# A change to a kernel

A Trainium2 kernel in raw Bass. Each change is traced through the code before it is run; then its result is given, and at the end why.

## The inputs

From the reference program:

~~~python
D_MODEL = 1024
BATCH = 1
SEQ = 512
DEPTH = 1
N_HEADS = 8
HEAD_DIM = D_MODEL // (2 * N_HEADS)
V_DIM = 2 * HEAD_DIM
ATT_QK_WIDTH = N_HEADS * 2 * HEAD_DIM
ATT_V_WIDTH = N_HEADS * V_DIM
ROPE_DIM = HEAD_DIM // 4
ROPE_THETA = 500000.0
Q_BLOCK = 128
POOL_WINDOWS = (2, 4, 8, 16)
N_POOL_GROUPS = 4
POOL_GROUP_IN = 128
POOL_WIDTH = N_POOL_GROUPS * POOL_GROUP_IN
POOL_GROUP_OUT = D_MODEL // N_POOL_GROUPS
N_BRANCHES = 2
D_FF = 4 * D_MODEL
IN_WIDTH = 2 * ATT_QK_WIDTH + ATT_V_WIDTH + POOL_WIDTH + N_BRANCHES * D_MODEL
RMS_EPS = 1e-6
SB_HEADS = 8
SB_HEAD_DIM = 64
SB_WIDTH = SB_HEADS * SB_HEAD_DIM
CONV_WIDTH = D_MODEL // 2
CONV_K = 3
MEM_LEN = 256
MEM_HEADS = 4
MEM_HEAD_DIM = D_MODEL // MEM_HEADS
FFN_HIDDEN = -(-8 * D_MODEL // (3 * 256)) * 256
EPS = 1e-6
IN_SPLITS = (SB_WIDTH, SB_WIDTH, SB_WIDTH, CONV_WIDTH, CONV_WIDTH, CONV_WIDTH, D_MODEL, D_MODEL)
IN_WIDTH_2 = sum(IN_SPLITS)
_drawn_inputs = setup_inputs
def setup_inputs(seed=0):
    out = dict(first_inputs(seed))
    for name, value in second_inputs(seed + 1).items():
        if name != "x":
            out[name + "_2"] = value
    return out
def setup_inputs(seed=0):
    import zlib
    import numpy as np
    out = dict(_drawn_inputs(seed))
    spreads = {}
    factors = {'lam_k1': 3.373,
     'lam_q2': 3.578,
     'subln_g': 5.017,
     'norm_mem_q_2': 8.0,
     'norm_mem_kv_2': 7.405,
     'norm_ffn_2': 8.0}
    for name, (base, spread) in spreads.items():
        noise = np.random.default_rng([zlib.crc32(name.encode()), seed]).standard_normal(out[name].shape)
        drawn = base * np.exp(spread * noise) if base else spread * noise
        out[name] = __import__('jax').numpy.asarray(drawn.astype(out[name].dtype))
    for name, factor in factors.items():
        out[name] = (out[name] * factor).astype(out[name].dtype)
    return out
~~~

## The kernel

This version passes the check below. Parts that the changes do not touch are left out, as marked.

~~~python
import math
from contextlib import ExitStack
import numpy as np
import concourse.bass as bass
from concourse import mybir
F32 = mybir.dt.float32
F32R = mybir.dt.float32r
I32 = mybir.dt.int32
ALU = mybir.AluOpType
ACT = mybir.ActivationFunctionType
AX = mybir.AxisListType.X
P = 128
S = 512
D = 1024
EPS = 1e-6
HEAD = 64
# ... lines 17 to 34 left out
ROT = slice(48, 80)
NRAW, NW = 3, 3
ON_POOL = ()
TABLES = {ACT.Exp: ("exp_and_others", "natural_log_exp_and_others"), ACT.Tanh: ("exp_and_others",),
          ACT.Ln: ("natural_log_exp_and_others",), ACT.Sigmoid: ("sigmoid_and_others",), ACT.Sin: ("trig_and_small",),
# ... lines 40 to 43 left out
HEADS_A = [(NAMES_A[word[0]], int(word[1])) for word in ORDER_A.split()]
FIRST_A, WAIT_A, PACE_A, BACKLOG = 6, 2, 7 / 3, 6
SPARE = -1
FREED_BY = {2: 0, 3: 1, 4: 2, 5: 3, 7: 4}
GROUPS = ((0, 1), (2,), (3,))
# ... lines 49 to 55 stand in the diff
CLOSING_A = (("pv_a", 6), ("sq_a", 7), ("sq_lo", 8), ("ss_a", 9), ("rs_a", 10), ("op_a", 11))
CLOSING_LAST = (("pv_a", 6), ("sq_a", 7), ("ss_a", 8), ("rs_a", 9), ("op_a", 10))
WARM = 11
HALVED = 4
def plan():
    u = [("va0", 0, 512), ("va", (0, 0), 512)]
    u += [("va", (h, kp), 1024) for h in range(2) for kp in range(4) if (h, kp) != (0, 0)]
    for kind, i in HEADS_A:
# ... lines 64 to 70 left out
    u += [("vb", (0, kp), 1024) for kp in range(4)]
# ... lines 72 to 79 left out
    u += [("vm", (0, kp), 1024) for kp in range(4)]
    u += [("qm", n, 1024) for n in range(8)]
    u += [("vm", (1, kp), 1024) for kp in range(4)]
# ... lines 83 to 88 left out
class Order:
# ... lines 90 to 92 left out
        self.clock, self.jobs = 0, {}
# ... lines 94 to 117 left out
    def later(self, n, *step, first=False):
        at = self.jobs.setdefault(self.clock + n, [])
        at.insert(0 if first else len(at), step)
# ... lines 121 to 190 left out
    def build(self):
# ... lines 192 to 213 left out
        for k in range(9):
            at = between.setdefault((1 + k // 4, k % 4), [])
# ... lines 216 to 261 left out
        for n, (kind, i) in enumerate(HEADS_A):
# ... lines 263 to 309 left out
    def close_a(self):
# ... lines 311 to 324 left out
        for n in range(8):
            step = ("residual", "wo", n)
            if n < 3:
                self.put("part", self.unit_of[step], self.turn_of.get(step, SPARE), 6, 8)
# ... lines 329 to 344 left out
    def mlp(self):
# ... lines 346 to 352 left out
            self.down(q)
            for f in range(16 + 8 * q, 24 + 8 * q):
                self.up(f)
                self.put("up", f)
# ... lines 357 to 369 stand in the diff
        between = {(0, 3): [("norm2",)]}
        for k in range(9):
            at = between.setdefault((1 + k // 4, k % 4), [])
            if k < 8:
                at.append(("xn_mul", k))
            if k > 0:
                at.append(("xn_lo", k - 1))
        between[2, 3].append(("cols", "mix"))
        self.v_gemm("vb", 0, 4, between)
        for m in range(4):
            self.later((1, 1, 3, 3)[m], "vev", "vb", 0, m)
        self.later(4, "norm2b")
        for k in range(8):
            self.later(8 + 3 * k, "scale_x", k)
        self.put("mask_b")
        evac = {"qb": ("qk_b", 0), "kb": ("qk_b", 1), "ub": ("conv_u",), "gc": ("conv_g",), "gb": ("conv_y",)}
        for name, p in PAIRS_B:
            step = (evac[name][0], p, *evac[name][1:])
            self.gemm(name, p, step)
            self.later(0, *step)
            if (name, p) == ("kb", 0):
                self.attention_b(self.clock + 2)
            elif name == "gc":
                self.later(1, "taps", p)
            elif name == "gb":
                self.later(1, "conv_split", p)
        def gates(n):
            for w in range(2):
                self.gemm(("sa", "sb")[w], n, ("gate_b", n, w))
                self.later(0, "gate_b", n, w)
# ... lines 400 to 519 left out
    def tally(self, *kinds, each=1, but=()):
        n, at = 0, {}
# ... lines 522 to 526 left out
    def before(self, *kinds):
        prev, at = None, {}
# ... lines 529 to 533 left out
def program(nc, a, out):
    order = Order()
    steps, units, unit_of, turn_of, freed_by = order.steps, order.units, order.unit_of, order.turn_of, order.freed_by
    tally, before = order.tally, order.before
    unit_at = {u: n for n, u in enumerate((name, i) for name, i, _ in units)}
    ctx = ExitStack()
    with ctx:
        def sb(name, shape, dt=F32):
            return ctx.enter_context(nc.sbuf_tensor(name, shape, dt))
        def pb(name, shape):
            return ctx.enter_context(nc.psum_tensor(name, shape, F32))
        def sem(name):
            return ctx.enter_context(nc.semaphore(name))
# ... lines 547 to 550 left out
        T = sb("T", [P, 8, S])
# ... lines 552 to 556 left out
        QK = sb("QK", [P, 2, 8, S], F32R)
        QKh, QKl = QK[:, 0, :, :], QK[:, 1, :, :]
        WTh, WTl = sb("WTh", [P, 4, S], F32R), sb("WTl", [P, 4, S], F32R)
        ID = sb("ID", [P, P])
        ONE = sb("ONE", [P, P], F32R)
        MSK = sb("MSK", [P, S])
# ... lines 563 to 566 left out
        SC = pb("SC", [P, 2, S])
        TP = pb("TP", [P, 2, S])
# ... lines 569 to 589 left out
        SCm = SC[:, :, :].rearrange("p a (b m) -> p (a b) m", b=2)
        zbuf = [(MGh, MGl), (Vh, Vl)]
        merged = [(QKh, QKl, k) for k in range(4)] + [(Vh, Vl, k) for k in range(4)]
# ... lines 593 to 607 left out
        def columns_of(i):
            return slice(2 * P, 3 * P) if i == 0 else slice(0, (i + 1) * P)
        def weight_of(s, c):
            t = group_of(s)
            return T[:, (3 + t % 3, 6 + t % 2)[c], columns_of(s % 4)]
        def w_tile(v):
            name, i, c = units[v]
            if name == "f2" and i >= HALVED:
                at = slice((i - HALVED) * c, (i - HALVED + 1) * c)
                return LASTh[:, at], LASTl[:, at]
            return WH[:, v % NW, 0:c], WL[:, v % NW, 0:c]
        def gain(c, k):
# ... lines 620 to 627 stand in the diff
            return SC[:, 1, :] if name == "attn" else M[:, :]
        def cols_bank(name):
            return TP[:, 1, :] if name == "attn" else M[:, :]
        def pm(h, m):
# ... lines 632 to 645 left out
        d_gain, d_id, d_lam, d_f, d_pos, d_mask, d_cnt, d_mem, d_out = (sem(f"d_{n}") for n in (
            "gain", "id", "lam", "f", "pos", "mask", "cnt", "mem", "out"))
# ... lines 648 to 680 left out
        v_bank, v_hi, v_lo = sem("v_bank"), sem("v_hi"), sem("v_lo")
        VEV = tally("vev")
# ... lines 683 to 724 left out
        sb_done, sb_masked, sb_fail, sb_win = sem("sb_done"), sem("sb_masked"), sem("sb_fail"), sem("sb_win")
        SB = tally("scores_b", each=2)
        wb_all, wb_done = sem("wb_all"), sem("wb_done")
        WB = tally("weights_b")
        tb_done, wtb_hi, wtb_lo = sem("tb_done"), sem("wtb_hi"), sem("wtb_lo")
        TB = tally("turn_b", each=2)
# ... lines 731 to 752 left out
        block = ctx.enter_context(nc.Block())
        @block.sync
        def _(e):
            cst = a["cst"]
            for step in steps:
# ... lines 758 to 773 left out
                elif kind == "consts":
                    e.dma_start(ID[:, :], cst[:, K_ID:K_ID + P]).then_inc(d_id, 16)
# ... lines 776 to 778 left out
                    e.dma_start(MSK[:, :], cst[:, K_MA:K_MA + S]).then_inc(d_mask, 16)
# ... lines 780 to 809 left out
                        sl = slot(2 * p + j // 2, j % 2)
                        e.dma_start(QK[ROT, :, sl, :].bitcast(F32), T[32 * j:32 * j + 32, 1:3, :]).then_inc(d_rout, 16)
                elif kind == "mask_b":
                    e.wait_ge(sa_max, 2 * SA["scores_a", 7, 3])
# ... lines 814 to 820 stand in the diff
                    e.wait_ge(out_done, OUT[step])
                    e.dma_start(out[n][:, hs], X[:, n, hs]).then_inc(d_out, 16)
            e.wait_ge(d_out, 16 * 16)
        @block.tensor
        def _(e):
            def mm(dst, st, mv, start=False, stop=False):
                return e.matmul(dst, st, mv, start=start, stop=stop, skip_group_check=True)
            def moving(name, i, k):
# ... lines 829 to 832 left out
                if name == "dn":
                    hi, lo = zbuf[i // 8 % 2]
                    return hi[:, k, :], lo[:, k, :]
                if name in ("f0", "f1", "f2"):
                    hi, lo = zbuf[int(name[1]) % 2]
                    return hi[:, k, :], lo[:, k, :]
                if name == "mx":
                    hi, lo, j = merged[k]
                    return hi[:, j, :], lo[:, j, :]
# ... lines 842 to 870 left out
            def g_bank(g):
                if g < 2:
                    e.wait_ge(v_lo, VEV["vev", "va", 0, g])
# ... lines 874 to 877 left out
            def m_bank(step):
                last = M_BEFORE[step]
                if last is None:
                    e.wait_ge(v_lo, VEV["vev", "va", 0, 3])
# ... lines 882 to 885 left out
            def chunks(u, g, k0, k1):
                name, i, width = units[u]
                dst = SC[:, 0, :] if g == SPARE else G[:, g % 2, 0:MEM] if name == "km" else G[:, g % 2, :]
# ... lines 889 to 894 left out
                for k in range(k0, k1):
                    c = slice(k * P, (k + 1) * P)
                    wh, wl = WH[:, u % NW, c], WL[:, u % NW, c]
                    hi, lo = moving(name, i, k)
# ... lines 899 to 901 left out
                    mm(dst, wh, hi, start=(k == 0))
                    if first:
                        e.wait_ge(*first[1])
                    mm(dst, wh, lo)
# ... lines 906 to 908 left out
                    t = mm(dst, wl, hi, stop=last)
                    if last:
                        t.then_inc(unit_done, 1)
            v_banks = {("va", 0): (G[:, 0, :], G[:, 1, :], O[:, :], M[:, :]),
                       ("va", 1): (SC[:, 0, :], SC[:, 1, :], TP[:, 0, :], TP[:, 1, :]),
                       ("vb", 0): (SC[:, 0, :], SC[:, 1, :], TP[:, 0, :], TP[:, 1, :]),
                       ("vm", 0): (TP[:, 0, :], TP[:, 1, :]), ("vm", 1): (O[:, :], M[:, :])}
            n = SA["scores_a", 7, 3]
            v_free = {("va", 1, 0): (lam_exp, 1), ("va", 1, 1): (ms_done, NRM["norm", "attn"]),
# ... lines 918 to 924 stand in the diff
            def pv_heads(bank, weights, v_of, vcol):
                c = slice(vcol * P, (vcol + 1) * P)
                wth, wtl = weights
                for j in range(4):
                    v = v_of(j)
                    mm(bank[:, j * P:S], Vh[:, v, c], wth[:, j, j * P:S], start=(j == 0))
                    mm(bank[:, j * P:S], Vh[:, v, c], wtl[:, j, j * P:S])
                    t = mm(bank[:, j * P:S], Vl[:, v, c], wth[:, j, j * P:S], stop=(j == 3))
                return t
            for step in steps:
                kind, arg = step[0], step[1:]
                if kind == "ones":
                    e.wait_ge(ones_set, 1)
                    for _ in range(WARM):
                        e.matmul(SC[:, 0, 0:P], ONEF, ONEF, start=True, stop=True)
                elif kind == "v_first":
# ... lines 941 to 945 left out
                    for m in range(4):
                        mm(banks[m], MGh[:, 0, m * P:(m + 1) * P], wh, start=True)
                    e.wait_ge(*lo_of[u])
                    for m in range(4):
                        mm(banks[m], MGh[:, 0, m * P:(m + 1) * P], wl)
                    e.wait_ge(x_lo, 1)
                    for m in range(4):
                        t = mm(banks[m], MGl[:, 0, m * P:(m + 1) * P], wh)
                    t.then_inc(unit_done, 1)
                elif kind == "mm":
                    u, g, part = arg
                    n = units[u][2] // P
                    chunks(u, g, 4 * part, min(n, 4) if part == 0 else n)
# ... lines 959 to 983 left out
                elif kind == "vmm":
                    u, m = arg
                    name, at, width = units[u]
# ... lines 987 to 993 left out
                    for kk, k in enumerate(ks):
                        c = slice(m * P, (m + 1) * P)
                        if name == "vm":
                            hi, lo = WTmh[:, k, c], WTml[:, k, c]
                        else:
                            hi, lo = MGh[:, k, c], MGl[:, k, c]
# ... lines 1000 to 1016 left out
                elif kind == "lam":
                    e.wait_ge(lam_prod, 1)
                    e.matmul(SC[:, 0, 0:2], ONEF[0:HEAD, :], LP, start=True, stop=True).then_inc(lam_sum, 1)
                elif kind == "norm":
# ... lines 1021 to 1023 left out
                    if ("acc_hi", arg[0]) in SQH:
# ... lines 1025 to 1027 left out
                        mm(M[:, :], ONE[:, :], SQl, stop=True).then_inc(sum_done, 1)
# ... lines 1029 to 1048 left out
                elif kind == "wp":
# ... lines 1050 to 1063 left out
                    mm(M[:, :], wl, MGh[:, 7, :], stop=True).then_inc(wp_first if j == 0 else unit_done, 1)
                elif kind == "scores_a":
                    h, i = arg
                    n = (i + 1) * P
                    sq_, sk_ = slot(h, 0), slot(h, 1)
                    qs = slice(i * P, (i + 1) * P)
# ... lines 1070 to 1072 left out
                    for part in range(3):
                        for c in range(2):
                            r = slice(c * HEAD, (c + 1) * HEAD)
                            q, k = ((QKh, QKh), (QKh, QKl), (QKl, QKh))[part]
                            if part == 0 and (h, i) == (0, 0):
                                e.wait_ge(v_lo, VEV["vev", "va", 1, c])
                            elif part == 0 and i != 1:
                                e.wait_ge(sa_max, 2 * SA[step] - 3 + c)
                            t = mm(SC[:, c, columns_of(i)], q[r, sq_, qs], k[r, sk_, 0:n], start=(part == 0), stop=(part == 2))
                            if part == 2:
                                t.then_inc(sa_done, 1)
                elif kind == "turn_a":
                    h, i = arg
                    src = weight_of(4 * h + i, 0)
                    if h == 0 and i < 2:
                        e.wait_ge(v_lo, VEV["vev", "va", 1, 2 + i])
# ... lines 1089 to 1093 left out
                    for j in range(i + 1):
                        t = e.transpose(TP[:, i % 2, j * P:(j + 1) * P], src[:, j * P:(j + 1) * P], ID[:, :])
                    t.then_inc(turned, 1)
                elif kind == "pv_a":
                    h = arg[0]
                    if h in (0, 4):
                        e.wait_ge(v_lo, VEV["vev", "va", h // 4, 3])
# ... lines 1101 to 1104 left out
                elif kind == "ss_a":
                    h = arg[0]
                    m_bank(step)
                    if h < 7:
                        e.wait_ge(oq_hi, OQH["sq_a", h])
                        mm(M[:, :], ONE[:, :], MGh[:, h, :], start=True)
                        e.wait_ge(oq_lo, OQH["sq_a", h])
                        mm(M[:, :], ONE[:, :], MGl[:, h, :], stop=True).then_inc(ss_done, 1)
                    else:
# ... lines 1114 to 1149 stand in the diff
                    for c, bank in enumerate((O, M)):
                        if p > 0:
                            e.wait_ge(ob_lo, 2 * p - 1 + c)
                        elif c == 0:
                            e.wait_ge(v_lo, VEV["vev", "vb", 0, 3])
# ... lines 1155 to 1157 left out
                        e.wait_ge(wtb_lo, 8 * p + 7 + c)
                        pv_heads(bank, turned_of(c), lambda j: j, p).then_inc(pvb_done, 1)
                elif kind == "scores_m":
                    h = arg[0]
                    for m in range(4):
                        dst = SC[:, m // 2, (m % 2) * MEM:(m % 2 + 1) * MEM]
                        if m % 2 == 0:
                            if h == 0:
                                e.wait_ge(sb_win, 16)
                            else:
                                e.wait_ge(sm_exp, 4 * h - 2 + m)
                        for kk in range(2):
                            c = 2 * h + kk
                            qs = slice(m * P, (m + 1) * P)
                            if m == 0:
                                e.wait_ge(km_hi, c + 1)
                                e.wait_ge(qm_hi, QM["qm", c])
                            mm(dst, MGh[:, c, qs], QMh[:, c, :], start=(kk == 0))
                            if m == 0:
                                e.wait_ge(g_empty, EMPTY["km", c])
                            mm(dst, MGh[:, c, qs], QMl[:, c, :])
                            if m == 0:
                                e.wait_ge(qm_lo, QM["qm", c])
                            t = mm(dst, MGl[:, c, qs], QMh[:, c, :], stop=(kk == 1))
                        t.then_inc(sm_done, 1)
                elif kind == "turn_m":
                    h = arg[0]
                    e.wait_ge(sm_done2, 4 * (h + 1))
                    for mb in range(2):
                        if h == 0:
                            e.wait_ge(v_lo, VEV["vev", "vm", 0, mb])
                        else:
                            e.wait_ge(tm_lo, 2 * (h - 1) + mb + 1)
                        for m in range(4):
                            t = e.transpose(TP[:, mb, m * P:(m + 1) * P], pm(h, m)[:, mb * P:(mb + 1) * P], ID[:, :])
                        t.then_inc(tm_done, 1)
                elif kind == "pv_m":
                    h = arg[0]
                    for dd in range(2):
# ... lines 1197 to 1202 left out
                        elif h == 2:
                            e.wait_ge(v_lo, VEV["vev", "vm", 1, dd])
                        else:
                            e.wait_ge(om_lo, 2 * (h - 1) + dd + 1)
                        for mb in range(2):
# ... lines 1208 to 1210 left out
                            e.wait_ge(v_lo, VEV["vev", "vm", col // S, mb])
# ... lines 1212 to 1217 left out
        def _(e):
# ... lines 1219 to 1223 left out
            def hi(dst, src, scale=1.0):
                return e.activation(dst, src, ACT.Copy, scale=scale)
            def root(ms, r, n):
# ... lines 1227 to 1230 left out
                e.activation(r, r, ACT.Exp, scale=-0.5).then_inc(r_exp, 1)
            x_of = {"mlp": "wo", "mq": "mx", "ffn": "om", "fin": "f2"}
            for step in steps:
# ... lines 1234 to 1314 left out
                elif kind == "lam":
                    table(ACT.Exp)
                    e.wait_ge(lam_sum, 1)
                    e.activation(LE, SC[:, 0, 0:2], ACT.Exp).then_inc(lam_exp, 1)
                elif kind == "vev":
# ... lines 1320 to 1334 left out
                    hi(Vh[:, v, :], src, 1.0 if name == "vm" else RC[:, m:m + 1]).then_inc(v_hi, 1)
# ... lines 1336 to 1340 left out
                elif kind == "sines":
# ... lines 1342 to 1345 left out
                    e.activation(SIN, A0, ACT.Sin, scale=SGN).then_inc(sin_done, 1)
                elif kind == "qk":
# ... lines 1348 to 1351 left out
                    hi(QKh[:, slot(h, w), :], G[:, turn_of[step] % 2, :], HEAD ** -0.5 if w == 0 else 1.0).then_inc(qk_hi, 1)
# ... lines 1353 to 1356 left out
                elif kind == "gate":
# ... lines 1358 to 1369 left out
                    e.activation(gate_of(h, w), G[:, turn_of[step] % 2, :], ACT.Tanh, scale=0.5).then_inc(g_moved, 1)
# ... lines 1371 to 1433 left out
                elif kind == "rs_a":
# ... lines 1435 to 1443 left out
                    e.activation(rs, rs, ACT.Exp, scale=-0.5).then_inc(rs_done, 1)
# ... lines 1445 to 1458 left out
                        else:
                            e.wait_ge(unit_done, {0: unit("wo", 7), 2: unit("dn", 7), 3: unit("dn", 15)}[q])
                    e.wait_ge(z_done, UP[step])
                    hi(zbuf[q % 2][0][:, c, :], T[:, 5 + 2 * (f % 2), :]).then_inc(z_hi, 1)
# ... lines 1463 to 1469 stand in the diff
                elif kind == "conv_u":
                    p = arg[0]
                    if p == 0:
                        e.wait_ge(xn_lo, 16)
# ... lines 1474 to 1481 left out
                        e.wait_ge(cy_lo, p)
                    hi(F[:, 1, :], F[:, 0, :], conv_tap(p, 2)).then_inc(c_first, 1)
                elif kind == "conv_split":
                    p = arg[0]
# ... lines 1486 to 1512 stand in the diff
                        r = slice(c * HEAD, (c + 1) * HEAD)
                        e.wait_ge(pvb_done, 2 * p + 1 + c)
                        hi(MGh[r, p, :], bank[r, :]).then_inc(ob_hi, 1)
                elif kind == "gate_b":
                    n, w = arg
                    table(ACT.Sigmoid)
# ... lines 1519 to 1525 left out
                    e.activation(sgb[n % 2][w], G[:, turn_of[step] % 2, :], ACT.Sigmoid).then_inc(g_moved, 1)
# ... lines 1527 to 1560 left out
                elif kind == "turn_m":
# ... lines 1562 to 1564 left out
                    for mb in range(2):
                        e.wait_ge(tm_done, 2 * h + mb + 1)
                        hi(Vh[:, 2 * (h % 2) + mb, :], TP[:, mb, :]).then_inc(tm_hi, 1)
# ... lines 1568 to 1597 left out
        def _(e):
            for step in steps:
# ... lines 1600 to 1606 left out
                elif kind == "sq" and arg[1] > 0:
# ... lines 1608 to 1611 left out
                    e.tensor_tensor(acc, acc, sqs[arg[1] % 2], ALU.add).then_inc(acc_done, 1)
# ... lines 1613 to 1618 left out
                elif kind == "sq_half" and arg[0] < 7:
# ... lines 1620 to 1626 left out
                    e.tensor_tensor(F[:, 0, hs], F[:, 0, hs], F[:, 1 + n % 2, hs], ALU.add).then_inc(fh_acc, 1)
        @block.vector
        def _(e):
            def lo(dst, src, hi, scale=None):
                if scale is None:
                    return e.tensor_tensor(dst, src, hi.bitcast(F32), ALU.subtract)
                return e.scalar_tensor_tensor(dst, src, scale, hi.bitcast(F32), ALU.mult, ALU.subtract)
            n_root = [0]
            def refine(ms, r, tmp):
# ... lines 1636 to 1641 left out
                e.scalar_tensor_tensor(r, tmp, 1.5, r, ALU.add, ALU.mult).then_inc(r_done, 1)
            n_win = 0
            for step in steps:
                kind, arg = step[0], step[1:]
                if kind == "split" and lo_of[arg[0]][0] is w_lo_dve:
# ... lines 1647 to 1650 left out
                    lo(wl, RAW[:, v % NRAW, 0:c], wh).then_inc(w_lo_dve, 1)
# ... lines 1652 to 1657 left out
                elif kind == "x_first_lo":
                    e.wait_ge(x_first, 1)
                    lo(MGl[:, 0, :], X[:, 0, :], MGh[:, 0, :], gain(G_ATTN, 0)).then_inc(x_lo, 1)
                elif kind == "xsplit":
                    st, k = arg
                    e.wait_ge(x_hi, XSH[step])
                    h_, l_ = (MGh, MGl) if st in (0, 2) else (XGh, XGl)
                    lo(l_[:, k, :], X[:, k, :], h_[:, k, :], gain(GAINS[st], k)).then_inc(x_lo, 1)
# ... lines 1666 to 1681 left out
                elif kind == "x_lo":
                    k = arg[0]
                    e.wait_ge(xn_hi, k + 1)
                    lo(XGl[:, k, :], X[:, k, :], XGh[:, k, :]).then_inc(xn_lo, 1)
# ... lines 1686 to 1693 left out
                elif kind == "xn_lo":
                    k = arg[0]
                    e.wait_ge(xn_hi, 9 + k)
                    lo(XGl[:, k, :], F[:, k % 2, :], XGh[:, k, :]).then_inc(xn_lo, 1)
                elif kind == "sq_lo":
                    h = arg[0]
                    e.wait_ge(oq_hi, OQH["sq_a", h])
                    lo(MGl[:, h, :], head_of(h), MGh[:, h, :]).then_inc(oq_lo, 1)
                elif kind == "acc_lo":
                    e.wait_ge(sq_hi, SQH["acc_hi", arg[0]])
                    lo(SQl, STAT[arg[0]][0], SQh).then_inc(sq_lo, 1)
                elif kind == "norm":
# ... lines 1706 to 1711 left out
                    e.tensor_scalar(ms, norm_bank(arg[0])[:, 0:n], 1.0 / D, EPS, ALU.mult, ALU.add).then_inc(ms_done, 1)
                    refine(ms, r, tmp)
                elif kind == "norm_half":
                    hs = slice(arg[0] * MEM, (arg[0] + 1) * MEM)
                    e.wait_ge(sum_done, SUM[step])
                    e.tensor_scalar(T[:, 6, hs], M[:, hs], 1.0 / D, EPS, ALU.mult, ALU.add).then_inc(ms_done, 1)
                    refine(T[:, 6, hs], RB[:, hs], T[:, 7, hs])
                elif kind == "norm2":
                    e.wait_ge(z_hi, UP["up", 31])
                    e.wait_ge(sum_done, SUM[step] - 1)
                    e.tensor_scalar(T[:, 6, :], M[:, :], EPS / D, EPS * EPS, ALU.mult, ALU.add).then_inc(n2_step, 1)
                    e.wait_ge(sum_done, SUM[step])
                    e.wait_ge(n2_step, 1)
                    e.scalar_tensor_tensor(T[:, 4, :], O[:, :], 1.0 / D, T[:, 6, :], ALU.mult, ALU.add).then_inc(ms_done, 1)
# ... lines 1726 to 1733 left out
                elif kind == "lam_prod":
                    e.wait_ge(d_lam, 16)
                    e.tensor_tensor(LP, SM[0:HEAD, 8:12:2], SM[0:HEAD, 9:12:2], ALU.mult).then_inc(lam_prod, 1)
# ... lines 1737 to 1740 left out
                elif kind == "vev":
# ... lines 1742 to 1747 left out
                    e.wait_ge(v_hi, VEV[step])
                    lo(Vl[:, v, :], src, Vh[:, v, :], None if name == "vm" else RC[:, m:m + 1]).then_inc(v_lo, 1)
                elif kind == "angles" and arg[0] == 0:
# ... lines 1751 to 1758 left out
                    e.tensor_scalar(A1, A1, MAGIC, None, ALU.add).then_inc(rot_step, 1)
                    e.wait_ge(rot_step, 4)
                    e.tensor_scalar(A1, A1, MAGIC, None, ALU.subtract).then_inc(rot_step, 1)
                elif kind == "angles" and arg[0] == 1:
                    for j, c in enumerate((C1, C2, C3)):
                        e.wait_ge(rot_step, 5 + j)
                        e.scalar_tensor_tensor(A0, A1, -c, A0, ALU.mult, ALU.add).then_inc(rot_step, 1)
                elif kind == "angles":
# ... lines 1767 to 1769 left out
                    e.tensor_tensor(A2, A2, A0, ALU.add).then_inc(rot_step, 1)
                    e.wait_ge(rot_step, 10)
                    e.tensor_scalar(A2, A2, math.pi / 2, None, ALU.add).then_inc(rot_step, 1)
# ... lines 1773 to 1775 left out
                elif kind == "qk":
# ... lines 1777 to 1779 left out
                    lo(QKl[:, slot(h, w), :], g, QKh[:, slot(h, w), :], HEAD ** -0.5 if w == 0 else None).then_inc(
                        g_empty, 1)
                elif kind == "rot_raw":
                    p = arg[0]
                    e.wait_ge(d_rin, 64 * (p + 1))
                    e.tensor_tensor(T[:, 0, :], T[:, 0, :], T[:, 1, :], ALU.add).then_inc(r_raw, 1)
# ... lines 1786 to 1797 left out
                elif kind == "rot_add":
# ... lines 1799 to 1801 left out
                    e.tensor_tensor(T[:, 0, :], T[:, 0, :], T[:, 2, :], ALU.add).then_inc(r_sum, 1)
                elif kind == "rot_lo":
                    p = arg[0]
                    e.wait_ge(r_hi, p + 1)
                    lo(RTl, T[:, 0, :], RTh).then_inc(r_lo, 1)
                elif kind == "win":
# ... lines 1808 to 1815 left out
                    e.tensor_tensor(F[:, dst, w:S], F[:, src, w:S], F[:, src, 0:S - w], ALU.add).then_inc(win_step, 1)
# ... lines 1817 to 1831 left out
                elif kind == "diff_lo":
                    d_ = F[:, (2, 1, 2, 1)[arg[0]], :]
                    e.wait_ge(pd_hi, PDH["diff_hi", arg[0]])
                    lo(MGl[:, 7, :], d_, MGh[:, 7, :]).then_inc(pd_lo, 1)
# ... lines 1836 to 1852 left out
                elif kind == "weights_a":
# ... lines 1854 to 1863 left out
                    e.scalar_tensor_tensor(w_, w_, RL[:, j:j + 1], p_, ALU.mult, ALU.add).then_inc(wa_done, 1)
                elif kind == "wt_a":
# ... lines 1866 to 1870 left out
                    lo(WTl[:, 0:n, c], v, WTh[:, 0:n, c]).then_inc(wt_lo, 1)
# ... lines 1872 to 1878 left out
                elif kind == "mix_o":
# ... lines 1880 to 1883 left out
                    e.scalar_tensor_tensor(m, m, 1.0, head_of(h), ALU.add, ALU.mult).then_inc(mr_first, 1)
                elif kind == "mix_y":
# ... lines 1886 to 1889 left out
                    e.scalar_tensor_tensor(pooled(h), y, 1.0, pooled(h), ALU.add, ALU.mult).then_inc(y_gated, 1)
                elif kind == "sum_a":
# ... lines 1892 to 1895 left out
                    e.tensor_tensor(m, m, pooled(h), ALU.add).then_inc(mr_done, 1)
                elif kind == "sum_lo":
                    h = arg[0]
                    e.wait_ge(mg_hi, MRH["sum_hi", h])
                    lo(MGl[:, h, :], gate_of(h, 0), MGh[:, h, :]).then_inc(mg_lo, 1)
                elif kind == "residual":
# ... lines 1902 to 1909 left out
                    e.tensor_tensor(X[:, n, :], X[:, n, :], bank, ALU.add).then_inc(g_empty, 1)
                elif kind == "up":
# ... lines 1912 to 1924 left out
                    lo(zl[:, c, :], z, zh[:, c, :]).then_inc(z_lo, 1)
# ... lines 1926 to 1931 left out
                elif kind == "qk_b":
# ... lines 1933 to 1935 left out
                    lo(QKl[:, s, :], G[:, turn_of[step] % 2, :], QKh[:, s, :], HEAD ** -0.5 if w == 0 else None).then_inc(
# ... lines 1937 to 1942 left out
                elif kind == "taps":
# ... lines 1944 to 1946 left out
                    e.scalar_tensor_tensor(c[:, 1:S], v[:, 0:S - 1], conv_tap(p, 1), c[:, 1:S], ALU.mult,
                                           ALU.add).then_inc(c_taps, 1)
                    e.wait_ge(c_taps, 2 * p + 1)
                    e.scalar_tensor_tensor(c[:, 2:S], v[:, 0:S - 2], conv_tap(p, 0), c[:, 2:S], ALU.mult,
                                           ALU.add).then_inc(c_taps, 1)
# ... lines 1952 to 1954 left out
                    e.wait_ge(c_taps, 2 * arg[0] + 2)
                    e.tensor_tensor(c, c, G[:, turn_of[step] % 2, :], ALU.mult).then_inc(g_empty, 1)
                elif kind == "conv_split":
                    p = arg[0]
# ... lines 1959 to 1991 stand in the diff
                        r = slice(c * HEAD, (c + 1) * HEAD)
                        e.wait_ge(ob_hi, 2 * p + 1 + c)
                        lo(MGl[r, p, :], bank[r, :], MGh[r, p, :]).then_inc(ob_lo, 1)
                elif kind == "branch":
# ... lines 1996 to 2000 left out
                elif kind == "merge_b":
# ... lines 2002 to 2004 left out
                    e.tensor_tensor(u0, u0, u1, ALU.add).then_inc(mb_sum, 1)
                    e.wait_ge(mb_hi, MB[step])
                    lo(L[:, k, :], u0, H[:, k, :]).then_inc(mb_lo, 1)
                elif kind == "mem_split":
# ... lines 2009 to 2017 left out
                    lo(WTml[:, k, :], y, WTmh[:, k, :]).then_inc(mem_lo, 1)
                elif kind == "km":
                    n = arg[0]
                    e.wait_ge(km_hi, n + 1)
                    lo(QMl[:, n, :], G[:, turn_of[step] % 2, 0:MEM], QMh[:, n, :]).then_inc(g_empty, 1)
                elif kind == "qm":
# ... lines 2024 to 2032 left out
                    lo(MGl[:, c, :], tq, MGh[:, c, :]).then_inc(qm_lo, 1)
# ... lines 2034 to 2046 left out
                elif kind == "turn_m":
                    h = arg[0]
                    for mb in range(2):
                        v = 2 * (h % 2) + mb
                        e.wait_ge(tm_hi, 2 * h + mb + 1)
                        lo(Vl[:, v, :], TP[:, mb, :], Vh[:, v, :]).then_inc(tm_lo, 1)
                elif kind == "pv_m":
                    h = arg[0]
                    for dd in range(2):
                        c = 2 * h + dd
                        e.wait_ge(om_hi, c + 1)
                        lo(MGl[:, c, :], (O[:, :], M[:, :])[dd], MGh[:, c, :]).then_inc(om_lo, 1)
# ... lines 2059 to 2065 left out
                elif kind == "fu":
# ... lines 2067 to 2078 left out
                    lo(zl[:, c, :], u_, zh[:, c, :]).then_inc(ff_lo, 1)
                elif kind == "res_half":
# ... lines 2081 to 2086 left out
                    e.tensor_tensor(X[:, n, hs], X[:, n, hs], G[:, turn_of[step] % 2, 0:MEM], ALU.add).then_inc(g_empty, 1)
# ... lines 2088 to 2164 left out
~~~

## The check

Each version is built for the chip and then run in the instruction-level simulator with its race detector on. The run must end, and the outputs must be finite and agree with the reference within bounds. A version can fail by a data race, a semaphore race, a deadlock, NaN or inf, wrong values, a read of memory that it has not written, or a refusal by the build. The simulator fills memory that was never written with NaN and refuses most reads of bytes that still belong to an earlier tile.

## Change 1, to the kernel above

~~~diff
--- before.py
+++ after.py
@@ -49,7 +49,7 @@
 STAGES_A = (("exp_a", 1), ("weights_a", 2), ("turn_a", 4), ("wt_a", 5))
 STAGES_B = (("fail_b", 1), ("weights_b", 2), ("turn_b", 4), ("wt_b", 5))
 CLOSING_B = (("pv_b", 6), ("out_b", 7))
-PACE_B = 2.25
+PACE_B = 3
 ORDER_B = "q0 k0 u0 q1 k1 c0 g0 u1 c1 q2 k2 g1 q3 k3 u2 c2 g2 u3 c3 g3"
 NAMES_B = {"q": "qb", "k": "kb", "u": "ub", "c": "gc", "g": "gb"}
 PAIRS_B = [(NAMES_B[word[0]], int(word[1])) for word in ORDER_B.split()]
@@ -357,13 +357,13 @@
         self.down(2)
         self.down(3)
     def attention_b(self, start):
-        for s in range(16):
-            p, i = s // 4, s % 4
-            o = start + int(s * PACE_B) - self.clock
-            self.later(o, "scores_b", p, i)
+        for t in range(12):
+            p, g = t // 3, t % 3
+            o = start + t * PACE_B - self.clock
+            self.later(o, "scores_b", p, g)
             for kind, n in STAGES_B:
-                self.later(o + n, kind, p, i)
-            if i == 3:
+                self.later(o + n, kind, p, g)
+            if g == 2:
                 for kind, n in CLOSING_B:
                     self.later(o + n, kind, p)
     def block_b(self):
@@ -620,8 +620,10 @@
             return GN[:, c + k:c + k + 1]
         def conv_tap(p, i):
             return GN[:, G_CONV + 3 * p + i:G_CONV + 3 * p + i + 1]
-        def weight_pair(s, n):
-            return T[:, 2 * (s % 2):2 * (s % 2) + 2, 0:n]
+        def weight_pair(t, at):
+            return T[:, 2 * (t % 2):2 * (t % 2) + 2, at]
+        def blocks_before(p, g):
+            return 4 * p + GROUPS[g][0]
         def turned_of(c):
             return ((WTh[:, :, :], WTl[:, :, :]), (QK[:, 0, 4:8, :], QK[:, 1, 4:8, :]))[c]
         def norm_bank(name):
@@ -814,7 +816,7 @@
                     for c in range(2):
                         e.dma_start(MSK[:, c * P:(c + 1) * P], cst[:, K_MB:K_MB + P]).then_inc(d_mask, 16)
                 elif kind == "mem_load":
-                    e.wait_ge(tb_done, TB["turn_b", 3, 3])
+                    e.wait_ge(tb_done, TB["turn_b", 3, 2])
                     e.dma_start(T[:, 0:4, :], a["mem"]).then_inc(d_mem, 16)
                 elif kind == "out":
                     n, hs = arg[0], slice(arg[1] * MEM, (arg[1] + 1) * MEM)
@@ -918,7 +920,7 @@
                       ("va", 1, 3): (col_done, COL["cols", "attn"]),
                       ("vb", 0, 0): (sa_max, 2 * n - 1), ("vb", 0, 1): (sa_max, 2 * n),
                       ("vb", 0, 2): (wt_lo, TURN["turn_a", 7, 2]), ("vb", 0, 3): (wt_lo, TURN["turn_a", 7, 3]),
-                      ("vm", 0, 0): (wtb_lo, TB["turn_b", 3, 3] - 1), ("vm", 0, 1): (wtb_lo, TB["turn_b", 3, 3]),
+                      ("vm", 0, 0): (wtb_lo, 2 * 16 - 1), ("vm", 0, 1): (wtb_lo, 2 * 16),
                       ("vm", 1, 0): (om_lo, 3), ("vm", 1, 1): (om_lo, 4)}
             m_free = {"mlp": (ss_ln, 8), "mem": (ob_lo, PVB["pv_b", 3]), "mq": (ms_done, NRM["norm", "mem"]),
                       "ffn": (om_lo, 8)}
@@ -1114,36 +1116,41 @@
                         e.wait_ge(o_sq, PVA["pv_a", h])
                         e.matmul(M[:, :], ONEF, head_of(h), start=True, stop=True).then_inc(ss_done, 1)
                 elif kind == "scores_b":
-                    p, i = arg
-                    s, n = 4 * p + i, (i + 1) * P
+                    p, g = arg
                     sq_, sk_ = 2 * (p % 2), 2 * (p % 2) + 1
-                    qs = slice(i * P, (i + 1) * P)
-                    if i == 0:
+                    if g == 0:
                         e.wait_ge(qkb_hi, QKB["qk_b", p, 1])
                         e.wait_ge(g_empty, EMPTY["qk_b", p, 1])
-                    for part in range(3):
-                        for c in range(2):
-                            r = slice(c * HEAD, (c + 1) * HEAD)
-                            q, k = ((QKh, QKh), (QKh, QKl), (QKl, QKh))[part]
-                            if part == 0 and s == 0:
-                                e.wait_ge(v_lo, VEV["vev", "vb", 0, c])
-                            elif part == 0:
-                                e.wait_ge(sb_win, s)
-                            t = mm(SC[:, c, 0:n], q[r, sq_, qs], k[r, sk_, 0:n], start=(part == 0), stop=(part == 2))
-                            if part == 2:
-                                t.then_inc(sb_done, 1)
+                    for i in GROUPS[g]:
+                        qs = slice(i * P, (i + 1) * P)
+                        for part in range(3):
+                            for c in range(2):
+                                r = slice(c * HEAD, (c + 1) * HEAD)
+                                q, k = ((QKh, QKh), (QKh, QKl), (QKl, QKh))[part]
+                                if part == 0 and (p, i) == (0, 0):
+                                    e.wait_ge(v_lo, VEV["vev", "vb", 0, c])
+                                elif part == 0 and i != 1:
+                                    e.wait_ge(sb_win, 3 * p + g)
+                                t = mm(SC[:, c, columns_of(i)], q[r, sq_, qs], k[r, sk_, 0:(i + 1) * P], start=(part == 0),
+                                       stop=(part == 2))
+                                if part == 2 and i == GROUPS[g][-1]:
+                                    t.then_inc(sb_done, 1)
                 elif kind == "turn_b":
-                    p, i = arg
-                    s, n = 4 * p + i, (i + 1) * P
-                    e.wait_ge(wb_done, s + 1)
+                    p, g = arg
+                    n_before = blocks_before(p, g)
+                    e.wait_ge(wb_done, n_before + len(GROUPS[g]))
                     for c in range(2):
-                        if s == 0:
+                        if n_before == 0:
                             e.wait_ge(v_lo, VEV["vev", "vb", 0, 2 + c])
+                        elif g == 1:
+                            e.wait_ge(wtb_lo, 2 * n_before - 2 + 2 * c)
                         else:
-                            e.wait_ge(wtb_lo, 2 * s - 1 + c)
-                        for j in range(i + 1):
-                            t = e.transpose(TP[:, c, j * P:(j + 1) * P], weight_pair(s, n)[:, c, j * P:(j + 1) * P],
-                                            ID[:, :])
+                            e.wait_ge(wtb_lo, 2 * n_before - 1 + c)
+                        for i in GROUPS[g]:
+                            at = columns_of(i)
+                            for j in range(i + 1):
+                                block = slice(at.start + j * P, at.start + (j + 1) * P)
+                                t = e.transpose(TP[:, c, block], weight_pair(3 * p + g, block)[:, c, :], ID[:, :])
                         t.then_inc(tb_done, 1)
                 elif kind == "pv_b":
                     p = arg[0]
@@ -1463,7 +1470,7 @@
                 elif kind == "qk_b":
                     p, w = arg
                     if w == 0 and p >= 2:
-                        e.wait_ge(sb_done, SB["scores_b", p - 2, 3])
+                        e.wait_ge(sb_done, SB["scores_b", p - 2, 2])
                     e.wait_ge(unit_done, gemm_done(step))
                     hi(QKh[:, 2 * (p % 2) + w, :], G[:, turn_of[step] % 2, :], HEAD ** -0.5 if w == 0 else 1.0).then_inc(
                         qkb_hi, 1)
@@ -1486,27 +1493,28 @@
                     e.wait_ge(g_empty, EMPTY["conv_y", p])
                     hi(MGh[:, 4 + p, :], F[:, 1, :]).then_inc(cy_hi, 1)
                 elif kind == "fail_b":
-                    p, i = arg
-                    s, n = 4 * p + i, (i + 1) * P
+                    p, g = arg
+                    t = 3 * p + g
+                    at = slice(0, (3 if g == 0 else g + 2) * P)
                     table(ACT.Sigmoid)
-                    if s == 0:
+                    if t == 0:
                         e.wait_ge(r_done, NRM["norm2b",])
                     else:
-                        e.wait_ge(wb_done, s)
-                    e.wait_ge(sb_masked, s + 1)
-                    e.activation(T[:, 4:6, 0:n], SC[:, :, 0:n], ACT.Sigmoid, scale=-1.0).then_inc(sb_fail, 1)
-                    if s >= 2:
-                        e.wait_ge(tb_done, 2 * s - 2)
-                    e.activation(weight_pair(s, n), SC[:, :, 0:n], ACT.Sigmoid).then_inc(sb_win, 1)
+                        e.wait_ge(wb_done, blocks_before(p, g))
+                    e.wait_ge(sb_masked, t + 1)
+                    e.activation(T[:, 4:6, at], SC[:, :, at], ACT.Sigmoid, scale=-1.0).then_inc(sb_fail, 1)
+                    if t >= 2:
+                        e.wait_ge(tb_done, 2 * t - 2)
+                    e.activation(weight_pair(t, at), SC[:, :, at], ACT.Sigmoid).then_inc(sb_win, 1)
                 elif kind == "wt_b":
-                    p, i = arg
-                    s, n = 4 * p + i, i + 1
+                    p, g = arg
                     for c in range(2):
-                        if i == 0 and p > 0:
+                        if g == 0 and p > 0:
                             e.wait_ge(pvb_done, 2 * p - 1 + c)
-                        e.wait_ge(tb_done, 2 * s + 1 + c)
-                        v = TP[:, c, 0:n * P].rearrange("p (j q) -> p j q", q=P)
-                        hi(turned_of(c)[0][:, 0:n, i * P:(i + 1) * P], v).then_inc(wtb_hi, 1)
+                        e.wait_ge(tb_done, 2 * (3 * p + g) + 1 + c)
+                        for i in GROUPS[g]:
+                            v = TP[:, c, columns_of(i)].rearrange("p (j q) -> p j q", q=P)
+                            hi(turned_of(c)[0][:, 0:i + 1, i * P:(i + 1) * P], v).then_inc(wtb_hi, 1)
                 elif kind == "out_b":
                     p = arg[0]
                     for c, bank in enumerate((O, M)):
@@ -1959,33 +1967,43 @@
                     e.wait_ge(cy_hi, p + 1)
                     lo(MGl[:, 4 + p, :], F[:, 1, :], MGh[:, 4 + p, :]).then_inc(cy_lo, 1)
                 elif kind == "scores_b":
-                    p, i = arg
-                    s = 4 * p + i
-                    dg = SC[:, :, i * P:(i + 1) * P]
-                    if s == 0:
+                    p, g = arg
+                    t = 3 * p + g
+                    if t == 0:
                         e.wait_ge(d_mask, 48)
-                    e.wait_ge(sb_done, 2 * s + 2)
-                    e.tensor_tensor(dg, dg, MSK[:, 0:2 * P].rearrange("p (c k) -> p c k", c=2), ALU.add).then_inc(sb_masked, 1)
+                    e.wait_ge(sb_done, 2 * t + 2)
+                    if g == 0:
+                        dg = SC[:, :, P:3 * P].rearrange("p c (i k) -> p c i k", i=2)
+                        mask = MSK[:, 0:2 * P].rearrange("p (i k) -> p i k", i=2).unsqueeze(1).to_broadcast([P, 2, 2, P])
+                    else:
+                        dg = SC[:, :, (g + 1) * P:(g + 2) * P]
+                        mask = MSK[:, 0:2 * P].rearrange("p (c k) -> p c k", c=2)
+                    e.tensor_tensor(dg, dg, mask, ALU.add).then_inc(sb_masked, 1)
                 elif kind == "weights_b":
-                    p, i = arg
-                    s, n = 4 * p + i, (i + 1) * P
-                    W_, fail = weight_pair(s, n), T[:, 4:6, 0:n]
-                    e.wait_ge(sb_fail, s + 1)
-                    for c in range(2):
-                        back = T[:, 4 + c, 0:n][:, ::-1]
-                        e.tensor_tensor_scan(back, back, back, 1.0, ALU.mult, ALU.min).then_inc(wb_all, 1)
-                    e.wait_ge(wb_all, 2 * s + 2)
-                    e.wait_ge(sb_win, s + 1)
-                    e.tensor_tensor(W_[:, :, 0:n - 1], W_[:, :, 0:n - 1], fail[:, :, 1:n], ALU.mult).then_inc(wb_done, 1)
+                    p, g = arg
+                    t = 3 * p + g
+                    e.wait_ge(sb_fail, t + 1)
+                    for i in GROUPS[g]:
+                        for c in range(2):
+                            back = T[:, 4 + c, columns_of(i)][:, ::-1]
+                            e.tensor_tensor_scan(back, back, back, 1.0, ALU.mult, ALU.min).then_inc(wb_all, 1)
+                    e.wait_ge(sb_win, t + 1)
+                    for i in GROUPS[g]:
+                        n = (i + 1) * P
+                        W_, fail = weight_pair(t, columns_of(i)), T[:, 4:6, columns_of(i)]
+                        e.wait_ge(wb_all, 2 * (4 * p + i + 1))
+                        e.tensor_tensor(W_[:, :, 0:n - 1], W_[:, :, 0:n - 1], fail[:, :, 1:n], ALU.mult).then_inc(wb_done, 1)
                 elif kind == "wt_b":
-                    p, i = arg
-                    s, n = 4 * p + i, i + 1
+                    p, g = arg
+                    n_done = 2 * blocks_before(p, g)
                     for c in range(2):
                         h_, l_ = turned_of(c)
-                        v = TP[:, c, 0:n * P].rearrange("p (j q) -> p j q", q=P)
-                        at = slice(i * P, (i + 1) * P)
-                        e.wait_ge(wtb_hi, 2 * s + 1 + c)
-                        lo(l_[:, 0:n, at], v, h_[:, 0:n, at]).then_inc(wtb_lo, 1)
+                        for i in GROUPS[g]:
+                            v = TP[:, c, columns_of(i)].rearrange("p (j q) -> p j q", q=P)
+                            at = slice(i * P, (i + 1) * P)
+                            n_done += 1
+                            e.wait_ge(wtb_hi, n_done)
+                            lo(l_[:, 0:i + 1, at], v, h_[:, 0:i + 1, at]).then_inc(wtb_lo, 1)
                 elif kind == "out_b":
                     p = arg[0]
                     for c, bank in enumerate((O, M)):
~~~

### Trace

1. Hunks in order.
 - `PACE_B` 2.25 becomes 3.
 - `attention_b`: 12 grouped steps (p, g) replace 16 (p, i).
 - `weight_pair(t, at)` and `blocks_before` are new; they touch T rows 0 to 3.
 - `mem_load`: its tb_done key changes.
 - `v_free`: wtb_lo waits become constants.
 - PE `scores_b` (SC, sb_win, sb_done) and `turn_b` (T, TP, wb_done, wtb_lo, tb_done).
 - ACT `qk_b`: its sb_done key changes.
 - ACT `fail_b` (SC, T 0 to 5, sb_fail, sb_win) and `wt_b` (TP, WTh/QK, wtb_hi).
 - DVE `scores_b` (SC, MSK, sb_masked), `weights_b` (wb_all, wb_done) and `wt_b` (TP, WTl/QK, wtb_lo).

2. Schedule. Offsets are 3t: t=2 gives 6, t=5 gives 15, t=8 gives 24, t=11 gives 33. The old int(2.25s) for s=3, 7, 11, 15 gives 6, 15, 24, 33. First steps of head pairs sit at 0, 9, 18, 27 in both. Closings and QK slot reuse keep their clocks. Turn t is at o+4, `fail_b` t+1 at o+4, wt t at o+5, turn t+1 at o+7, `pv_b` at o+6 after the last wt. Every wait points at an earlier clock; no cycle appears.

3. Column packing. `columns_of(0)` is 256:384, `columns_of(1)` is 0:256, `columns_of(2)` is 0:384, `columns_of(3)` is 0:512. Group 0 fills 0:384 and ACT reads `slice(0, 3 * P)`. Groups 1 and 2 read 384 and 512. No unwritten SC or T column is read.

4. Could a second `start` in an SC bank damage block 0? All three parts of i=0 finish for both c before i=1 begins. The Trainium skill's PSUM page says `first_mm` clears bits, not data, so finished sums of block 0 stay. The i=1 matmuls need no sb_win wait, because the i=0 waits precede them in order on PE. sb_done rises only at i=1, two per group, so DVE's `2 * t + 2` is 2, 4, ..., 24 and keeps DVE out until the whole group is written.

5. Mask. Diagonals of group 0 are 128:256 (i=1) and 256:384 (i=0), exactly P:3P. Group 1 gives 256:384, group 2 gives 384:512. Both halves of MSK hold the same K_MB block, so the broadcast over c is the right value. The operand has three free dimensions with a zero step; one input is PSUM and one SBUF. That many free dimensions fits the 4-D layout named for operands.

6. `fail_b`. wb_done rises once per block. t=1 waits 2, t=2 waits 3, t=3 waits 4, t=11 waits 15. Each equals all blocks of t-1, so T 4:6 is free. tb_done `2 * t - 2` is 2 at t=2 (turn 0 done), 20 at t=11 (turns 0 to 9 done). T pair t%2 is free then.

7. `weights_b`. In group 0 of p=0 four scans raise wb_all to 4; the products wait 2 and 4. For p=3, i=3 the wait is 32. The product for i=0 uses 256:383 against 257:384, inside its own block; for i=1, 0:255 against 1:256. Values line up with the old form.

8. `turn_b`. wb_done waits are 2, 3, 4, then 6, ..., 16. Bank c release: at g=1, p=0, n_before is 2, waits are 2 and 4. Lo increments run c0 i0, c0 i1, c1 i0, c1 i1, so 2 ends bank 0 and 4 ends bank 1. At g=2, n_before 3, waits 5 and 6, correct. At p=1 g=0, 7 and 8, correct. The last, p=3 g=2, waits 29 and 30, correct. Local name `block` is local to the tensor function and does not touch the decorators.

9. Totals. wtb_lo reaches 8p+7 and 8p+8 per head pair, matching `pv_b`; 31 and 32 at the end match `v_free`. TB for (3, 2) is 24, the true final tb_done. SB for (p-2, 2) is 6(p-1). Uses of WB in omitted lines are not visible.

10. `wt_b` numerically: ACT waits 2t+1+c on tb_done, then issues hi for c0 i0, c0 i1, c1 i0, c1 i1, each raising wtb_hi. DVE waits 1, 2, 3, 4 in that same order. pvb_done is awaited before the first write of each c. SBUF data is ordered.

11. Who reads bank TP[:, 0] at the same time? In group 0, ACT's first `hi(...)` reads TP[:, 0, 256:384] and raises wtb_hi to 1. DVE passes `e.wait_ge(wtb_hi, n_done)` with n_done=1 and reads TP[:, 0, 256:384]. ACT meanwhile runs on to i=1 and reads TP[:, 0, 0:256], with no wait in between. Same bank, same quadrants, two engines. Is there any line that orders them? DVE's wait needs only 1, while ACT's second read gives 2; ACT's only waits are tb_done and pvb_done, already met. Nothing does.

12. The same happens in bank 1: DVE passes wtb_hi 3 while ACT reads block 1 of TP[:, 1]. It recurs at p=1, 2, 3. The old form made one ACT read per bank, and DVE entered bank c only after it. Disjoint columns do not help: the PSUM page states that a ScalarE read with a VectorE read in one bank and quadrant raises a collision, and that synchronisation must go by bank. Groups 1 and 2 have one read per bank and stay clean.

13. Weighing. Counts, columns, masks and schedule hold. The remaining fault is the unordered ACT/DVE pair in the TP banks in every group 0, first met at p=0. Some doubt stays on whether the checker treats two reads of one bank as a conflict, and on the omitted lines. The forecast is a PSUM bank conflict.

Verdict before the run: it fails with a data race (chance of passing: 37 in 100).

### Result

The version failed with a data race.

~~~text
PsumBankConflict: PSUM bank conflict (core 0): DVE READ(TP) and the earlier Activation READ(TP) both use PSUM bank 4, partitions 0-31, and nothing orders them: the earlier instruction is Activation instruction #468 and engine DVE is only synchronized with Activation instructions through #467.
Prior Instruction I-11164 : ACT Activation out=[dt.float32r@WTh_set+128:[[2048, 128], [512, 2], [1, 128]]] in=[dt.float32@TP_set:[[1024, 128], [1, 256]], 0, 1, 0] func=ActivationFunctionType.Copy  update:S[wtb_hi]++1
Current Instruction I-13942 : DVE TensorTensor wait:S[wtb_hi]>=1 out=[dt.float32r@WTl_set:[[2048, 128], [1, 128]]] in=[dt.float32@TP_set+256:[[1024, 128], [1, 128]], dt.float32@WTh_set:[[2048, 128], [1, 128]]] op=AluOpType.subtract  update:S[wtb_lo]++1
~~~

## Trying a fix

Step 11 found this fault: instruction #468 is the ACT copy of TP columns 0:256, which raises `wtb_hi` to 2, while the DVE subtract at column 256 waits only for 1, hence order through #467. DVE must wait for every ACT read of a bank.

~~~diff
--- before.py
+++ after.py
@@ -1999,9 +1999,9 @@
                     for c in range(2):
                         h_, l_ = turned_of(c)
+                        n_done += len(GROUPS[g])
+                        e.wait_ge(wtb_hi, n_done)
                         for i in GROUPS[g]:
                             v = TP[:, c, columns_of(i)].rearrange("p (j q) -> p j q", q=P)
                             at = slice(i * P, (i + 1) * P)
-                            n_done += 1
-                            e.wait_ge(wtb_hi, n_done)
                             lo(l_[:, 0:i + 1, at], v, h_[:, 0:i + 1, at]).then_inc(wtb_lo, 1)
                 elif kind == "out_b":
~~~

In group 0 of head pair 0 DVE now waits for 2 before bank 0 and 4 before bank 1, so both ACT reads of a bank precede its first subtract. ACT's copies never wait on these subtracts within a group, so no cycle arises, and `wtb_lo` keeps its counts and order. Groups 1 and 2 wait as before. The risk is a later fault that the first stop hid, likely in an omitted line. Chance of passing: 87 in 100.

The patched version deadlocked.

~~~text
DeadlockException: Deadlock detected!
simulate(): machine quiescent with 22 timeline(s) still parked — deadlock:
  core 0 I-11712: parked on DeviceAcquire { device: Engine { engine: Activation, component: WAIT_STAGE }, role: OTHER, parts: DeviceParts { mask: 65535, mode: 0 } }
  core 0 I-11712: parked on SemWait { wait: SyncWait { sync_type: semaphore, id: 227, ant_name: Some("sm_neg"), wait_mode: sem_ge_imm, wait_value: Some(1), wait_reg: None }, receive_overhead_ns: 8 }
  core 0 I-11713: parked on DeviceAcquire { device: Engine { engine: Activation, component: WAIT_STAGE }, role: OTHER, parts: DeviceParts { mask: 65535, mode: 0 } }
  core 0 I-11714: parked on DeviceAcquire { device: Engine { engine: Activation, component: WAIT_STAGE }, role: OTHER, parts: DeviceParts { mask: 65535, mode: 0 } }
[cut]
~~~

### A second try, on top of the first

The first fault is gone: no bank conflict is reported, and another fault now shows. ACT instruction I-11712 waits for `sm_neg` to reach 1; the message is cut after its first entries. `sm_neg` likely follows the `scores_m` matmuls in omitted DVE lines. On PE, `scores_m` for h=0 waits `e.wait_ge(sb_win, 16)`. Change 1 has `fail_b` raise `sb_win` once per group: three groups in each of four head pairs give 12, where 16 single blocks gave 16 before. So PE never issues those matmuls, and ACT waits on their result. The repair must wait for the last group's Sigmoid read of SC, which is 12. Other printed totals hold: `wtb_lo` still reaches 32 and `TB` for (3, 2) is 24.

~~~diff
--- before.py
+++ after.py
@@ -1171,5 +1171,5 @@
                         if m % 2 == 0:
                             if h == 0:
-                                e.wait_ge(sb_win, 16)
+                                e.wait_ge(sb_win, 12)
                             else:
                                 e.wait_ge(sm_exp, 4 * h - 2 + m)
~~~

The wait now asks for 12, which the Sigmoid of group 2 in head pair 3 supplies. That read is the last one of SC, and ACT waited for the mask add before it, so PE may overwrite both banks. No earlier wait changes. The remaining risk is another count of 16 groups in an omitted line, or a fault in the memory attention that the stall hid; the printed counts speak against it. Chance of passing: 88 in 100.

The patched version passed the check.

The run confirms both repairs together, in the simulator and not on a chip; the first was also run alone and ended in the deadlock, while the second was never run without the first. The patch cures both faults and keeps the grouping. It gives up DVE's subtract of block 0 while ACT copies block 1. Raising `wtb_hi` once per bank, with its waits recounted, is another place to mend. The first try's "likely in an omitted line" was false: the wait stood in printed `scores_m`. The link from `sm_neg` to `scores_m` guesses at omitted lines; that the hang went away when only this wait was changed bears out the wait, not the path between.

## Why change 1 failed

The Trainium skill's PSUM page gives the rule: two engines must not touch one bank and quadrant unordered, reads included. Before the change, ACT made one read per bank and DVE waited for that read, which kept them apart. A chip could be harmed where the two reads overlap in time, since the page found that colliding readers mostly get wrong data. The second rule is that a wait above the total its semaphore can reach never ends.

The trace in hindsight. The forecast was right, and steps 11 and 12 decided it.

Step 2 is false in "Every wait points at an earlier clock": with the total of `sb_win` lowered, no clock satisfies the wait that `scores_m` kept for h=0. Step 13 is false in "Counts, columns, masks and schedule hold" and in "The remaining fault": there were two faults, the other a hang on every schedule. Step 9 never counts `sb_win`, though its waiter is printed. Step 1 is false in a point without effect: `blocks_before` only computes a count and touches no row of T.

The first run settles the doubt in step 13 on whether two reads count as a conflict: they do. Step 9 left omitted uses of WB open; the patched version touches none of them and passed.

To carry over. When steps are grouped so that one engine accesses a PSUM bank several times, check that each of those accesses is ordered with the other engine's accesses to the same bank and quadrant, not only the one to the same columns. Recount every waiter on each semaphore whose count changes, unchanged lines included.
